# Two-layer block: adaptive norm, five attention mixers, gated output

A Trainium2 kernel in raw Bass, and a series of changes to it. Each change is traced through the code, then its result is given.

The kernel runs a setup and then a loop of `DEPTH` layers, with one instruction stream per engine ordered by hand-placed semaphores. In the setup, eight modulation weight units pass through the three-slot `ring`. For each unit the vector engine sums the first `DVE_TILES` tiles into `acc`, TensorE multiplies the remaining tiles and adds `acc` in PSUM, and `first_mod` moves the sums into `mod`. Meanwhile ScalarE squares the input into `xg`, GpSimd adds the squares, and one matmul with `fst("mean")` gives the mean from which `rb` is formed by `Ln` and `Exp`. Each layer then follows the item list `MAIN`, in which projections, attention units and modulation chunks are interleaved across the engines.

## The inputs

The reference program's inputs, by name, type and shape:

~~~text
x: float32 [1, 512, 1024]
c: float32 [1, 1024]
rms_g: float32 [2, 1024]
w_ada: float32 [2, 1024, 3072]
b_ada: float32 [2, 3072]
w_in: float32 [2, 1024, 3732]
mla_q_norm: float32 [2, 192]
mla_w_uq: float32 [2, 192, 384]
mla_kv_norm: float32 [2, 128]
mla_w_ukv: float32 [2, 128, 512]
fox_b_f: float32 [2, 4]
nsa_cmp_pos: float32 [2, 2, 32, 64]
nsa_cmp_w1: float32 [2, 2, 2048, 64]
nsa_cmp_w2: float32 [2, 2, 64, 64]
out_norm_g: float32 [2, 1024]
w_out: float32 [2, 1024, 1024]
final_g: float32 [1024]
~~~

## The kernel

This version passes the check below. Parts that the changes do not touch are left out, as marked.

~~~python
from contextlib import ExitStack
import numpy as np
import concourse.bass as bass
from concourse import mybir
F32 = mybir.dt.float32
BF16 = mybir.dt.bfloat16
ALU = mybir.AluOpType
ACT = mybir.ActivationFunctionType
AX_X = mybir.AxisListType.X
P = 128
D, SEQ, DEPTH = 1024, 512, 2
KD = D // P
NB = SEQ // P
H, HD = 4, 64
GW = H * HD
Q_LORA, KV_LORA, ROPE = 192, 128, 32
QK_W = HD + ROPE
TOPK = min(256, SEQ // 4)
CMP_LEN, CMP_STRIDE = 32, 16
N_CMP = (SEQ - CMP_LEN) // CMP_STRIDE + 1
NCP = 32
CMP_J = CMP_LEN // 2
EPS = 1e-6
MASKED = -1e30
TAKEN = -3e38
LOWEST = -2e38
F32R = mybir.dt.float32r
SPLIT = {"A1": (276, "t"), "A2": (128, "c"), "IQ": (128, "c"), "CM": (128, "c"), "FQ": (256, "c"), "FK": (256, "c"),
         "FV": (256, "t"), "GZ0": (256, "t"), "NQ": (256, "c"), "SW": (256, "cv"), "DQ": (256, "c"), "DK": (256, "c"),
         "DV": (256, "t"), "GZ1": (256, "t"), "GZ3": (256, "t"), "GZ2": (256, "t"),
         "O0": (256, "o"), "O1": (256, "o"), "O2": (256, "o"), "O3": (256, "o")}
SPLIT_NAMES = list(SPLIT)
NSP = len(SPLIT)
PIECES = 4
SLOT = KD * 256
RING = 3
N_GATE, N_SS = 4, 8
ADA_CHUNKS = 4
DVE_TILES = 6
UQ_W, UKV_W, CMPW_W = 2 * H * QK_W, 2 * GW, CMP_J * HD
assert NSP % 2 == 0
def steps_of(name):
    width, how = SPLIT[name]
    if how == "t":
        return [(name, i, "t") for i in range(NB)]
    if how == "cv":
        return [(name, 0, "c"), (name, 1, "c"), (name, 2, "v")]
    return [(name, i, "c") for i in range(width // P)]
STEPS = [s for n in SPLIT_NAMES if n[0] != "O" for s in steps_of(n)]
STEP_NO = {s: n for n, s in enumerate(STEPS)}
MIXERS = ["mla", "fox", "sel", "win", "dsa"]
UNITS = [(m, i, h) for m in MIXERS for i in range(NB) for h in range(H)]
NUN = len(UNITS)
OUT_COL = {"mla": 0, "fox": GW, "dsa": 2 * GW, "sel": 3 * GW, "win": 3 * GW}
FILLERS = SPLIT_NAMES[6:16]
PER_FILL = NUN // len(FILLERS)
CS_AT = 26
ADA_FROM = 44
CT_ORDER = [0, 1, 2, 3, 6, 7, 4, 5]
def main_items():
    items = []
    def split(c):
        return [("split", c, p) for p in range(PIECES)]
    def proj(name, part=None):
        st = steps_of(name)
        return [("proj", s, 0, KD) for s in (st if part is None else [st[part]])]
    items += [("norm",)] + split(1) + [("first",)] + split(2)
    items += proj("A2") + split(3) + [("latr",)] + proj("IQ") + split(4) + [("kvs",), ("lat",), ("foxT",)]
    items += proj("CM") + split(5) + [("blk",), ("uq",), ("ik",)]
    items += proj("FQ", 0) + [("ukv",), ("idx", 1)] + proj("FQ", 1) + split(6) + [("hid",)]
    items += proj("FK", 0) + [("idx", 2), ("mq",)] + proj("FK", 1) + [("mk",), ("idx", 3)] + split(7)
    ada_chunks = (N_GATE + N_SS) * ADA_CHUNKS
    done_chunks = 0
    turn_at = None
    top = [(r, i) for r in range(TOPK // 8) for i in range(1, NB)]
    for t in range(NUN):
        at_unit = len(items)
        items.append(("unit", t))
        name = FILLERS[t // PER_FILL]
        work = [(s, k) for s in steps_of(name) if s[2] != "v" for k in range(KD)]
        n = t % PER_FILL
        mine = work[len(work) * n // PER_FILL:len(work) * (n + 1) // PER_FILL]
# ... lines 83 to 99 left out
        for at, what in ((2, ("kc",)), (4, ("fb", 0)), (6, ("fb", 1)), (8, ("fb", 2)), (10, ("fb", 3)), (CS_AT, ("cs", 0)), (CS_AT + 1, ("cs", 1)), (CS_AT + 2, ("csoft",)), (CS_AT + 7, ("cturn",)),
                         (CS_AT + 9, ("cval", 0)), (CS_AT + 11, ("cval", 1)), (20, ("gss", 0)), (22, ("gn", 0)), (60, ("gss", 1)), (68, ("gn", 1)),
                         (70, ("gss", 3)), (76, ("gn", 3))):
            if t == at:
                items.append(what)
        if t >= ADA_FROM:
            upto = ada_chunks * (t - ADA_FROM + 1) // (NUN - ADA_FROM)
            for j in range(done_chunks, upto):
                items.append(("ada", j // ADA_CHUNKS, j % ADA_CHUNKS))
# ... lines 109 to 121 left out
MAIN = main_items()
# ... lines 123 to 134 left out
RING_UNITS = ring_order()
NR = len(RING_UNITS)
FIRST_UNITS = N_SS + 1
assert NR % RING == 0 and FIRST_UNITS % RING == 0
POS = {u: n for n, u in enumerate(RING_UNITS)}
def unit_width(u):
    kind, n = u
    if kind == "split":
        return KD * SPLIT[SPLIT_NAMES[n % NSP]][0]
    return {"uq": UQ_W, "ukv": UKV_W, "cmpk": CMPW_W, "cmpv": CMPW_W, "ada": SLOT}[kind]
WIDTHS = [unit_width(u) for u in RING_UNITS]
OFFSETS = [sum(WIDTHS[:n]) for n in range(NR + 1)]
A1_W = SPLIT["A1"][0]
FIRST_W = N_SS * SLOT + KD * A1_W
C_QL, C_IK, C_IW, C_FF, C_NG, C_KR = 0, 192, 224, 228, 232, 244
def columns(widths):
    at, out = 0, {}
    for name, w in widths:
        out[name] = (at, at + w)
        at += w
    return out, at
PR, PR_W = columns([("b_gate", KD), ("b_next", 2 * KD), ("rms_next", KD), ("out_g", KD), ("q_g", 2), ("kv_g", 1),
# ... lines 157 to 159 left out
CO, CO_W = columns([("ident", P), ("alibi", H * SEQ), ("mask", SEQ), ("cmpb", NB * H * NCP), ("cos", NB * 16),
                    ("sin", NB * 16), ("selrow", H * P)])
def program(nc, x_t, first, w_first, w_all, par, const, y_t):
    xs = nc.dram_tensor("xs", (P, KD, SEQ), F32).ap()
    with ExitStack() as ctx:
        def sb(name, shape, dt=F32):
            return ctx.enter_context(nc.sbuf_tensor(name, shape, dt))
        def sem(name):
            return ctx.enter_context(nc.semaphore(name))
# ... lines 169 to 183 left out
        acc = sb("acc", [P, 2, 256])
        rb = sb("rb", [P, SEQ])
        identb, maskb = sb("identb", [P, P], BF16), sb("maskb", [P, P], BF16)
        work = [None] + [sb(f"work{i}", [P, P * (i + 1)]) for i in range(1, NB)]
# ... lines 188 to 203 left out
        ps = ctx.enter_context(nc.psum_tensor("ps", [P, 8, 512], F32))
        MISC = 1
        flat_o = o_sb[:, :, :].rearrange("p i d -> p (i d)")
        flat_s = sz[:, :, :].rearrange("p i d -> p (i d)")
        xT = flat_s.rearrange("p (k t) -> p k t", k=KD)
        xg = flat_o.rearrange("p (k t) -> p k t", k=KD)
        q_tm = flat_o[:, 0:NB * H * QK_W].rearrange("p (i h e) -> p i h e", i=NB, h=H)
        k_tm = flat_o[:, NB * H * QK_W:2 * NB * H * QK_W].rearrange("p (i h e) -> p i h e", i=NB, h=H)
        rt = [flat_o[:, 3072 + 256 * n:3072 + 256 * n + 256].rearrange("p (i h e) -> p i h e", i=NB, h=H)
              for n in range(4)]
        qn = flat_s[:, 0:768].rearrange("p (i c) -> p i c", i=NB)
        qlT = [flat_s[:, 1280:1792], flat_s[:, 1792:2304]]
        klT = flat_s[:, 2304:2816]
        ikd = flat_s[:, 2816:3328].rearrange("p (i g c) -> p i g c", i=NB, g=H)
        pct, otmp = tm[:, :, 0:P], tm[:, :, P:P + HD]
        squares, squares_l = tm[:, 0:2, 0:P], pr_[2]
        kvsq = pr_[0]
        fcum = flat_s[0:H, 3328:3840]
        cmp2 = mk[:, 0:2, :]
        blk = mq[:, :, :].rearrange("p h t -> p (h t)")[:, 0:2 * CMP_J * N_CMP].rearrange(
            "p (s j n) -> p s j n", s=2, j=CMP_J)
        nq, sw_k = mk[:, 0:2, :], [mk[:, 2, :], mk[:, 3, :]]
        nvT = flat_s[:, 1280:1792]
        dq, dk, dv = mq[:, 0:2, :], mq[:, 2:4, :], v_tm
        rl = fb
        flat_fb = fb[:, :, :].rearrange("p h t -> p (h t)")
        ez_a, ez_b = (flat_fb[:, n:n + NB * GW].rearrange("p (i c) -> p i c", i=NB) for n in (0, NB * GW))
        ez_of = {0: o_sb[:, :, 2 * GW:3 * GW], 1: ez_a, 3: ez_b, 2: ez_a}
        sqr = [pr_[0], pr_[1]]
        sqa = pr_[2]
        def con(name):
            return cst[:, CO[name][0]:CO[name][1]]
        def par_(name):
            return prm[:, PR[name][0]:PR[name][1]]
        def fst(name):
            return prf[:, P0[name][0]:P0[name][1]]
        ident = con("ident")
        alibi = con("alibi").rearrange("p (h t) -> p h t", h=H)
        cosv = con("cos").rearrange("p (i e) -> p i e", i=NB).unsqueeze(2)
        sinv = con("sin").rearrange("p (i e) -> p i e", i=NB).unsqueeze(2)
        selrow = con("selrow").rearrange("p (h c) -> p h c", h=H)
        late, eps, one = fst("late"), fst("eps"), fst("one")
        w_loaded = [sem(f"w_loaded{n}") for n in range(RING)]
        s_hi = sem("s_hi")
        s_lo = sem("s_lo")
        w_done = sem("w_done")
        w_direct = sem("w_direct")
        w_ada = sem("w_ada")
        par_loaded, first_loaded, const_loaded = sem("par_loaded"), sem("first_loaded"), sem("const_loaded")
        x_moved = sem("x_moved")
        go = sem("go")
        setup_act, setup_dve, setup_pe, setup_sq, setup_ms = (
            sem(n) for n in ("setup_act", "setup_dve", "setup_pe", "setup_sq", "setup_ms"))
        setup_fill, setup_sum, fin_out, y_stored = sem("setup_fill"), sem("setup_sum"), sem("fin_out"), sem("y_stored")
        layer_sems = []
        def lsem(name):
            layer_sems.append(sem(name))
            return layer_sems[-1]
# ... lines 262 to 288 left out
        def linker(eng, s):
            count = [0]
            def link(ins):
                count[0] += 1
                ins.then_inc(s, 1)
                eng.wait_ge(s, count[0])
            return link
        PER_RING = 16 * (NR // RING)
        def raw(u):
            return ring[(FIRST_UNITS + POS[u]) % RING][:, 0:unit_width(u)]
        def wait_raw(eng, layer, u):
            n = FIRST_UNITS + POS[u]
            eng.wait_ge(w_loaded[n % RING], layer * PER_RING + 16 * (n // RING + 1))
        def wait_done(eng, layer, c):
            eng.wait_ge(w_done, layer * NSP + c + 1)
        def split_done(c):
            width = SPLIT[SPLIT_NAMES[c % NSP]][0]
            return [w[c % 2][:, 0:KD * width].rearrange("p (k c) -> p k c", k=KD) for w in (w_hi, w_lo)]
        def piece(c, p, view):
            n = KD * SPLIT[SPLIT_NAMES[c % NSP]][0] // PIECES
            return view[:, n * p:n * p + n]
# ... lines 310 to 319 left out
        N_PREP = sum(1 for s in STEPS if s not in filler_steps)
        def wait_step(eng, layer, s):
            if s == last_of[s[0]]:
                wait_done(eng, layer, SPLIT_NAMES.index(s[0]))
            else:
                eng.wait_ge(s_proj, sum(1 for q in STEPS[:STEP_NO[s] + 1] if q != last_of[q[0]]))
        SETUP_DVE = 1 + N_SS + 1
        block = ctx.enter_context(nc.Block())
        @block.sync
        def _(sp):
            sp.dma_start(prf[:], first).then_inc(first_loaded, 16)
            sp.dma_start(ring[0][:, 0:KD * A1_W], w_first[:, N_SS * SLOT:FIRST_W]).then_inc(w_loaded[0], 16)
            for n in range(N_SS):
                if n + 1 == RING:
# ... lines 334 to 341 left out
            def used(layer, pos):
                if pos < 0:
                    if layer == 0:
                        sp.wait_ge(setup_pe, N_SS + pos + 1)
                        return
                    layer, pos = layer - 1, NR + pos
# ... lines 348 to 350 left out
                elif kind == "ada":
                    sp.wait_ge(w_ada, N_SS + layer * (N_GATE + N_SS) + n + 1)
                else:
                    sp.wait_ge(w_direct, layer * 4 + ["uq", "ukv", "cmpk", "cmpv"].index(kind) + 1)
# ... lines 355 to 387 left out
        def _(pe):
            mm, tp = nc.tensor.matmul, nc.tensor.transpose
            free = {}
            def take(banks, *by):
                for b in dict.fromkeys(free[b] for b in banks if b in free):
                    pe.wait_ge(*b)
                for b, f in zip(banks, by * len(banks) if len(by) == 1 else by):
                    free[b] = f
            def three(out, lhs, rhs, k, start, stop):
                mm(out, lhs[0][k], rhs[0][k], start=start, stop=False)
                mm(out, lhs[0][k], rhs[1][k], start=False, stop=False)
                return mm(out, lhs[1][k], rhs[0][k], start=False, stop=stop)
# ... lines 400 to 408 left out
            def bank_out(s):
                n = SPLIT[s[0]][0] if s[2] == "t" else SEQ
                return ps[:, BANK[s], 0:n]
            def finish_step(last, s):
                last.then_inc(w_done if s == last_of[s[0]] else s_proj, 1)
# ... lines 414 to 442 left out
            def ik(layer):
                take([4], (s_ikT, 2))
                pe.wait_ge(s_ikd, 1)
                for i in range(NB):
                    last = tp(ps[:, 4, P * i:P * i + P], ikd[:, i].rearrange("p g c -> p (g c)"), ident)
                last.then_inc(s_ikp, 1)
# ... lines 449 to 462 left out
            def foxT(layer):
                take([7], (s_fcum, 1))
                pe.wait_ge(s_fls, 1)
                for i in range(NB):
                    last = tp(ps[0:H, 7, P * i:P * i + P], fls[:, i, :], ident)
                last.then_inc(s_flp, 1)
            def kvs(layer):
                take([6], (s_kvr, 1))
                pe.wait_ge(s_evac, STEP_NO[last_of["A2"]] + 1)
                for i in range(NB):
                    last = mm(ps[:, 6, i:i + 1], kvsq[:, P * i:P * i + P], one, start=True, stop=True)
                last.then_inc(s_kvs, 1)
# ... lines 475 to 493 left out
            def ukv(layer):
                wait_raw(pe, layer, ("ukv", 0))
                for i in range(NB):
                    take([4 + i], (s_ukve, i + 1))
                    last = mm(ps[:, 4 + i, :], klT[:, P * i:P * i + P], raw(("ukv", 0)), start=True, stop=True)
                    last.then_inc(s_ukv if i < NB - 1 else w_direct, 1)
# ... lines 500 to 509 left out
            def kc(layer):
                pe.wait_ge(s_hid, 2)
                mm(ps[:, MISC, 0:N_CMP], par_("w2k")[0:HD, :], hidk[:, 0:N_CMP], start=True, stop=True)
                mm(ps[:, MISC, P:P + HD], hidv[:, :, :].rearrange("p g n -> p (g n)"), par_("w2v")[0:HD, :],
                   start=True, stop=True).then_inc(s_kcp, 1)
            def heads(src, made, done):
                for h in range(H):
                    take([4 + h], (done, h + 1))
                    for i in range(NB):
                        last = tp(ps[0:QK_W, 4 + h, P * i:P * i + P], src[:, i, h, :], ident)
                    last.then_inc(made, 1)
            def mqT(layer):
                pe.wait_ge(s_rope, 1)
                heads(q_tm, s_mqp, s_mq)
            def mkT(layer):
                pe.wait_ge(s_rope, 2)
                heads(k_tm, s_mkp, s_mk)
            def fbT(layer, h):
                pe.wait_ge(s_kc, 2) if h == 0 else pe.wait_ge(s_fb, h)
                mm(ps[:, MISC, :], selrow[0:H, h, :], fcum, start=True, stop=True).then_inc(s_fbp, 1)
            def cs(layer, odd):
                if odd:
# ... lines 532 to 542 left out
            def cmp_turn(layer):
                pe.wait_ge(s_evac, STEP_NO["SW", 2, "v"] + 1)
                pe.wait_ge(s_pc, 1)
                for i in range(NB):
                    last = tp(ps[:, MISC, P * i:P * i + P], pc[:, i].rearrange("p h n -> p (h n)"), ident)
                last.then_inc(s_pctp, 1)
# ... lines 549 to 555 left out
            def scores(u):
# ... lines 557 to 586 left out
                if mask is not None:
                    for v in (u, u + 1):
                        mm(ps[:, 2 + v % 2, mask[1]:w], identb[:, :], mask[0][:, :], start=False,
                           stop=True).then_inc(s_sc, 1)
            def turn(u):
                _, i, _ = UNITS[u]
# ... lines 593 to 621 left out
            def adasum(layer, n):
# ... lines 623 to 627 left out
                for m in range(2):
                    last = mm(ps[:, MISC, m:m + 1], acc[:, n % 2, P * m:P * m + P], one, start=True, stop=True)
                last.then_inc(s_adap, 1)
            def yT(layer, k):
# ... lines 632 to 640 left out
            def out(layer, n, k0, k1):
                c = NSP - 4 + n // 2
                if k0 == 0 and n == 0:
                    pe.wait_ge(s_evac, len(STEPS))
                    pe.wait_ge(s_mod, N_GATE + N_SS)
                if k0 == 0 and n % 2 == 0:
                    pe.wait_ge(s_lo, layer * (PIECES * NSP) + PIECES * (c + 1))
                if n == 2:
                    pe.wait_ge(s_oT, KD)
                if k0 == 0 and n >= 4:
                    pe.wait_ge(s_x, n - 3)
                ws = split_done(c)
                for j in range(k0, k1):
                    k = CT_ORDER[j]
                    pe.wait_ge(s_oT, j + 1)
                    lhs = [[w[:, k, P * (n % 2):P * (n % 2) + P]] for w in ws]
                    rhs = [[h[:, k, :]] for h in (h_hi, h_lo)]
                    last = three(ps[:, n % 4, :], lhs, rhs, 0, j == 0, j == KD - 1)
                if k1 == KD:
                    last.then_inc(w_done if n % 2 else s_out, 1)
            def rms(layer):
                pe.wait_ge(s_sqa, KD - 2)
                mm(ps[:, 7, :], fst("mean"), sqa[:, :], start=True, stop=False)
                pe.wait_ge(s_sq, KD)
                mm(ps[:, 7, :], fst("mean"), sqr[(KD - 1) % 2][:, :], start=False, stop=True).then_inc(s_ms, 1)
            do = {"first": first_unit, "proj": proj, "ik": ik, "idx": idx, "foxT": foxT, "lat": lat, "kvs": kvs, "uq": uq,
                  "ukv": ukv, "hid": hid, "kc": kc, "mq": mqT, "mk": mkT, "fb": fbT, "cs": cs, "cturn": cmp_turn,
                  "cval": cmp_values, "unit": unit, "adasum": adasum, "yT": yT, "out": out, "rms": rms}
            pe.wait_ge(first_loaded, 16)
            for n in range(N_SS):
                if n == N_SS - 1:
                    pe.wait_ge(setup_sq, KD - 1)
                    mm(ps[:, 6, :], fst("mean"), xg[:, 0, :], start=True, stop=True).then_inc(setup_ms, 1)
                pe.wait_ge(w_loaded[(n + 1) % RING], 16 * ((n + 1) // RING + 1))
                pe.wait_ge(setup_dve, 1 + n)
                w = ring[(n + 1) % RING][:, 0:SLOT].rearrange("p (k c) -> p k c", k=KD)
                for m in range(2):
                    for k in range(DVE_TILES, KD):
                        mm(ps[:, 7, m:m + 1], w[:, k, P * m:P * m + P], sc[:, k:k + 1], start=k == DVE_TILES, stop=False)
                    if m == 0:
                        pe.wait_ge(w_ada, n + 1)
                    last = mm(ps[:, 7, m:m + 1], acc[:, n % 2, P * m:P * m + P], one, start=False, stop=True)
                last.then_inc(setup_pe, 1)
            pe.wait_ge(setup_dve, SETUP_DVE)
            pe.wait_ge(setup_fill, 3)
            with pe.Fori(0, DEPTH) as layer:
                for kind, *args in MAIN:
                    if kind in do:
                        do[kind](layer, *args)
                pe.sem_inc(arrived, 1)
                pe.wait_ge(go, layer + 1)
        @block.scalar
        def _(act):
            a, cp = nc.scalar.activation, nc.scalar.copy
            lo, hi = slice(0, 64), slice(64, P)
            def split(layer, c, p, wait=True):
                if wait and p == 0:
                    wait_raw(act, layer, ("split", c))
                    if c >= 2:
                        wait_done(act, layer, c - 2)
                src = raw(("split", c)) if wait else ring[0][:, :]
                cp(piece(c, p, w_hi[c % 2]), piece(c, p, src)).then_inc(s_hi, 1)
            def norm(layer):
                for k in range(KD):
                    act.wait_ge(s_xg, k + 1)
                    a(h_hi[:, k, :], xg[:, k, :], ACT.Identity, bias=mod[:, k:k + 1]).then_inc(s_hhi, 1)
            def evac(layer, s, k0, k1):
                if k1 < KD:
# ... lines 709 to 749 left out
            def first_unit(layer):
                for s in steps_of("A1"):
                    evac(layer, s, 0, KD)
            def latr(layer):
                act.wait_ge(s_fa, 1)
                link(a(fe[:, :, :], fa[:, :, :], ACT.Exp, scale=-1.0))
                a(fl[:, :, :], fe[:, :, :], ACT.Ln, bias=1.0).then_inc(s_fl, 1)
                act.wait_ge(s_gd, 1)
                a(ge[:, :, :, :], gd[:, :, :, :], ACT.Exp).then_inc(s_ge, 1)
# ... lines 759 to 761 left out
            def kvs(layer):
                act.wait_ge(s_kvs, 1)
                a(llr[:, 1, :], ps[:, 6, 0:NB], ACT.Ln, bias=eps, scale=1.0 / KV_LORA).then_inc(s_kvr, 1)
                act.wait_ge(s_kvr, 1)
                link(a(lss[:, 1, :], llr[:, 1, :], ACT.Exp, scale=-0.5))
            def ik(layer):
                act.wait_ge(s_ikp, 1)
                cp(ikr[0][:, :], ps[:, 4, :]).then_inc(s_ikh, 1)
# ... lines 770 to 776 left out
            def lat(layer):
                act.wait_ge(s_latp, 1)
                g = par_("q_g")
                a(qlT[0], ps[:, 4, :], ACT.Copy, scale=g[:, 0:1]).then_inc(s_latT, 1)
                a(qlT[1][0:64, :], ps[0:64, 5, :], ACT.Copy, scale=g[0:64, 1:2]).then_inc(s_latT, 1)
# ... lines 782 to 799 left out
            def hid(layer):
                act.wait_ge(w_direct, layer * 4 + 4)
                hp = ps[0:HD, 4, 0:2 * NCP].rearrange("p (s n) -> p s n", s=2)[:, :, 0:N_CMP]
                a(hide[:, :, 0:N_CMP], hp, ACT.Exp, scale=-1.0).then_inc(s_hide, 1)
# ... lines 804 to 810 left out
            def heads(dst, made, done):
                for h in range(H):
                    act.wait_ge(made, h + 1)
                    cp(dst[0:QK_W, h, :], ps[0:QK_W, 4 + h, :]).then_inc(done, 1)
            def fbT(layer, h):
                act.wait_ge(s_isc, H * (NB - 1))
                act.wait_ge(s_fbp, h + 1)
                cp(fb[:, h, :], ps[:, MISC, :]).then_inc(s_fb, 1)
            def csoft(layer):
                act.wait_ge(s_csub, 1)
                a(pc[:, :, :, 0:N_CMP], pc[:, :, :, 0:N_CMP], ACT.Exp).then_inc(s_cexp, 1)
            def cmp_turn(layer):
                act.wait_ge(s_pctp, 1)
                cp(pct, ps[:, MISC, :].rearrange("p (i q) -> p i q", i=NB)).then_inc(s_pct, 1)
            def unit(layer, t):
                if t < NUN:
                    w = P * (UNITS[t][1] + 1)
                    buf = pr_[t % 3][:, 0:w]
                    act.wait_ge(s_ttr, t + 1)
                    a(buf, buf, ACT.Exp, bias=nmx[:, t:t + 1], scale=-1.0, accum_out=rsum[:, t:t + 1]).then_inc(s_exp, 1)
                u = t - 2
                if 0 <= u < NUN and u % 2 == 0:
# ... lines 833 to 837 left out
            def sigmoid(layer, g):
                act.wait_ge(s_evac, STEP_NO[last_of[f"GZ{g}"]] + 1)
                link(a(ez_of[g], ez_of[g], ACT.Ln, bias=1.0))
                a(ez_of[g], ez_of[g], ACT.Exp, scale=-1.0).then_inc(s_sig, 1)
            gn_order = {0: 1, 1: 2, 3: 3, 2: 4}
            def group_norm(layer, m):
                act.wait_ge(s_norm, {0: 4, 1: 8, 3: 16, 2: 20}[m])
                for i in range(NB):
                    last = a(squares, o_sb[:, i, GW * m:GW * m + GW].rearrange("p (a b) -> p a b", a=2), ACT.Square, accum_out=gss[:, m, i:i + 1])
                    link(last)
                link(a(gln[:, m, :], gss[:, m, :], ACT.Ln, bias=eps, scale=1.0 / GW))
                a(grs[:, m, :], gln[:, m, :], ACT.Exp, scale=-0.5).then_inc(s_grs, 1)
            def yT(layer, k):
                act.wait_ge(s_yp, CT_ORDER.index(k) + 1)
                j = CT_ORDER.index(k)
                a(h_hi[:, k, :], ps[:, 2 + j % 2, :], ACT.Copy, scale=par_("out_g")[:, k:k + 1]).then_inc(s_oThi, 1)
            def x(layer, k):
                act.wait_ge(s_x, k + 1)
                if k >= 3:
                    act.wait_ge(s_sqa, k - 2)
                dst = sqa if k == 0 else sqr[k % 2]
                a(dst[:, :], xT[:, k, :], ACT.Square).then_inc(s_sq, 1)
            def rms(layer):
                act.wait_ge(s_ms, 1)
                link(a(rb[:, :], ps[:, 7, :], ACT.Ln, bias=eps))
                link(a(rb[:, :], rb[:, :], ACT.Exp, scale=-0.5))
            do = {"split": split, "norm": norm, "first": first_unit, "proj": evac, "latr": latr, "ik": ik, "idx": idx,
                  "lat": lat, "kvs": kvs, "uq": uq, "ukv": ukv, "hid": hid, "kc": kc,
                  "mq": lambda layer: heads(mq, s_mqp, s_mq), "mk": lambda layer: heads(mk, s_mkp, s_mk),
                  "fb": fbT, "csoft": csoft, "cturn": cmp_turn, "unit": unit, "sig": sigmoid, "gss": group_norm, "yT": yT, "x": x, "rms": rms}
            nc.scalar.preload_act_table_set("natural_log_exp_and_others")
            act.wait_ge(first_loaded, 16)
            a(sct[:, :], fst("c"), ACT.Exp, scale=-1.0).then_inc(setup_act, 1)
            act.wait_ge(w_loaded[0], 16)
            for p in range(PIECES):
                split(0, 0, p, wait=False)
            act.wait_ge(x_moved, 16)
            for k in range(KD):
                a(xg[:, k, :], xT[:, k, :], ACT.Square).then_inc(setup_act, 1)
            act.wait_ge(setup_ms, 1)
            a(rb[:, :], ps[:, 6, :], ACT.Ln, bias=eps).then_inc(setup_act, 1)
            act.wait_ge(setup_act, KD + 2)
            a(rb[:, :], rb[:, :], ACT.Exp, scale=-0.5).then_inc(setup_act, 1)
            act.wait_ge(setup_dve, SETUP_DVE)
            act.wait_ge(setup_fill, 3)
            with act.Fori(0, DEPTH) as layer:
                link = linker(act, a_link)
                for kind, *args in MAIN:
                    if kind in do:
                        do[kind](layer, *args)
                act.sem_inc(arrived, 1)
                act.wait_ge(go, layer + 1)
        @block.vector
        def _(dve):
            v = nc.vector
            def heads_of(ap):
                return ap.rearrange("p (h e) -> p h e", h=H)
            def norm(layer):
                for k in range(KD + 1):
                    if k < KD:
                        v.scalar_tensor_tensor(out=xg[:, k, :], in0=xT[:, k, :], scalar=gs[:, k:k + 1], in1=rb[:, :],
                                               op0=ALU.mult, op1=ALU.mult).then_inc(s_xg, 1)
                    if k:
                        dve.wait_ge(s_hhi, k)
                        v.scalar_tensor_tensor(out=h_lo[:, k - 1, :], in0=xg[:, k - 1, :], scalar=mod[:, k - 1:k],
                                               in1=h_hi[:, k - 1, :].bitcast(F32), op0=ALU.add,
                                               op1=ALU.subtract).then_inc(s_h, 1)
            def casts(layer):
                dve.wait_ge(const_loaded, 16)
                v.tensor_copy(identb[:, :], ident)
                v.tensor_copy(maskb[:, :], con("mask")[:, SEQ - P:SEQ]).then_inc(s_cast, 1)
            def latr(layer):
                dve.wait_ge(par_loaded, layer * 16 + 16)
                dve.wait_ge(s_evac, STEP_NO[last_of["A1"]] + 1)
                bf = par_("b_f").unsqueeze(1).broadcast_to([P, NB, H])
                link(v.tensor_tensor(fy[:, :, :], tm[:, :, C_FF:C_FF + H], bf, ALU.add))
                v.scalar_tensor_tensor(out=fa[:, :, :], in0=fy[:, :, :], scalar=-1.0, in1=fy[:, :, :],
                                       op0=ALU.mult, op1=ALU.max).then_inc(s_fa, 1)
                v.tensor_scalar(gd[:, :, :, :].rearrange("p i h b -> p i (h b)"), tm[:, :, C_NG:C_NG + 3 * H],
                                -1.0, 80.0, ALU.mult, ALU.min).then_inc(s_gd, 1)
                for i in range(NB):
                    link(v.tensor_tensor_reduce(squares_l[:, 0:Q_LORA], tm[:, i, 0:Q_LORA], tm[:, i, 0:Q_LORA], 1.0, 0.0,
                                                ALU.mult, ALU.add, lss[:, 0, i:i + 1]))
                dve.sem_inc(s_lss, 1)
                dve.wait_ge(x_moved, layer * (16 * (KD + 1)) + 16)
                v.tensor_copy(ikd, tm[:, :, C_IK:C_IK + 32].unsqueeze(2).broadcast_to([P, NB, H, 32])).then_inc(s_ikd, 1)
                dve.wait_ge(s_fl, 1)
                v.scalar_tensor_tensor(out=fls[:, :, :], in0=fy[:, :, :], scalar=0.0, in1=fl[:, :, :],
# ... lines 926 to 932 left out
            def ik(layer):
                dve.wait_ge(s_ikh, 1)
                v.tensor_tensor(ikr[1][:, :], ps[:, 4, :], ikr[0][:, :].bitcast(F32), ALU.subtract).then_inc(s_ikT, 1)
            def evac(layer, s, k0, k1):
                if s[0] == "IQ" and k1 == KD:
                    dve.wait_ge(s_evac, STEP_NO[s] + 1)
                    v.tensor_tensor(iqr[1][:, :], ps[:, BANK[s], :], iqr[0][:, :].bitcast(F32), ALU.subtract)\
                        .then_inc(s_ikT, 1)
            def blocks(layer):
                dve.wait_ge(s_evac, STEP_NO[last_of["CM"]] + 1)
                pos = par_("pos").rearrange("p (s j) -> p s j", s=2)
                for s in range(2):
                    src = bass.AP(tensor=cmp2[:, s, :].tensor, offset=cmp2[:, s, :].offset,
                                  ap=[cmp2[:, s, :].ap[0], [2, CMP_J], [CMP_STRIDE, N_CMP]])
                    v.tensor_tensor(blk[:, s], src, pos[:, s, :].unsqueeze(2).broadcast_to([P, CMP_J, N_CMP]),
                                    ALU.add).then_inc(s_blk, 1)
            def rope(x1, x2, y1, y2):
                cb, sb_ = cosv.broadcast_to([P, NB, H, 16]), sinv.broadcast_to([P, NB, H, 16])
# ... lines 951 to 954 left out
                v.tensor_tensor(y1, rt[0], rt[1], ALU.subtract)
                v.tensor_tensor(y2, rt[2], rt[3], ALU.add).then_inc(s_rope, 1)
            def uq(layer):
                dve.wait_ge(s_uqe, NB)
                x1, x2 = q_tm[:, :, :, HD:HD + 16], q_tm[:, :, :, HD + 16:HD + 32]
                rope(x1, x2, x1, x2)
                dve.wait_ge(s_rope, 1)
            def ukv(layer):
                k1 = tm[:, :, C_KR:C_KR + 16].unsqueeze(2).broadcast_to([P, NB, H, 16])
                k2 = tm[:, :, C_KR + 16:C_KR + 32].unsqueeze(2).broadcast_to([P, NB, H, 16])
                dve.wait_ge(s_ukve, NB)
                rope(k1, k2, k_tm[:, :, :, HD:HD + 16], k_tm[:, :, :, HD + 16:HD + 32])
            def foxT(layer):
                dve.wait_ge(s_flp, 1)
                v.tensor_tensor_scan(fcum, one[0:H, :].broadcast_to([H, SEQ]), ps[0:H, 7, :], 0.0, ALU.mult,
                                     ALU.add).then_inc(s_fcum, 1)
            def idx(layer, i):
                w = P * (i + 1)
                for h in range(H):
                    dve.wait_ge(s_relu, H * (i - 1) + h + 1)
                    before_ = con("mask")[:, SEQ - w:SEQ] if h == 0 else work[i][:, :]
                    v.scalar_tensor_tensor(out=work[i][:, :], in0=rl[:, h, 0:w],
                                           scalar=tm[:, i, C_IW + h:C_IW + h + 1], in1=before_,
                                           op0=ALU.mult, op1=ALU.add).then_inc(s_isc, 1)
                    dve.wait_ge(s_isc, H * (i - 1) + h + 1)
            def hid(layer):
# ... lines 981 to 988 left out
            def top(layer, r, i):
                n = len(tops)
                tops[r, i] = n
                if r:
                    dve.wait_ge(s_top, 2 * tops[r - 1, i] + 2)
                v.max(top8[:, i, :], work[i][:, :]).then_inc(s_top, 1)
                dve.wait_ge(s_top, 2 * n + 1)
                v.match_replace(work[i][:, :], top8[:, i, :], work[i][:, :], TAKEN).then_inc(s_top, 1)
            def select(layer):
                dve.wait_ge(s_top, 2 * len(tops))
                for i in range(1, NB):
                    v.tensor_scalar(selm[i][:, :], work[i][:, :], LOWEST, MASKED, ALU.is_gt, ALU.mult).then_inc(s_selm, 1)
# ... lines 1001 to 1028 left out
            def normalise(g):
# ... lines 1030 to 1040 left out
                if m in ("sel", "win"):
                    link(v.tensor_tensor(otmp, o, fac, ALU.mult))
                    v.tensor_tensor(heads_of(dst), heads_of(dst), otmp, ALU.add).then_inc(s_norm, 1)
                else:
                    v.tensor_tensor(heads_of(dst), o, fac, ALU.mult).then_inc(s_norm, 1)
            def unit(layer, t):
                if t < NUN:
# ... lines 1048 to 1056 left out
                    v.tensor_tensor_reduce(pr_[t % 3][:, 0:w], ps[:, 2 + t % 2, 0:w], bias, -scale, 3e38,
                                           ALU.add, ALU.min, nmx[:, t:t + 1]).then_inc(s_ttr, 1)
                u = t - 2
                if 0 <= u < NUN and u % 2 == 1:
# ... lines 1061 to 1068 left out
            def silu(layer, g):
                silus.append(g)
                dve.wait_ge(s_sig, len(silus))
                z = sz[:, :, GW * g:GW * g + GW]
                v.tensor_tensor(z, z, ez_of[g], ALU.mult).then_inc(s_silu, 1)
# ... lines 1074 to 1082 left out
            def ada_tiles(w, n, tiles, wait):
                dst = acc[:, n % 2, :]
                for k in tiles:
                    if k == 0:
                        last = v.tensor_scalar(dst, w[:, k, :], sc[:, k:k + 1], None, ALU.mult)
                    else:
                        last = v.scalar_tensor_tensor(out=dst, in0=w[:, k, :], scalar=sc[:, k:k + 1], in1=dst,
                                                      op0=ALU.mult, op1=ALU.add)
                    wait(last, k)
            def ada(layer, n, c):
# ... lines 1093 to 1097 left out
                def wait(last, k):
                    if k == KD - 1:
                        last.then_inc(w_ada, 1)
                        dve.wait_ge(w_ada, layer * (N_GATE + N_SS) + N_SS + n + 1)
                        dve.sem_inc(s_acc, 1)
                    else:
                        link(last)
                ada_tiles(raw(u).rearrange("p (k c) -> p k c", k=KD), n, (2 * c, 2 * c + 1), wait)
            def adasum(layer, n):
                dve.wait_ge(s_adap, n + 1)
                c = 2 * KD + 2 * n if n < N_GATE else 2 * (n - N_GATE)
                b = par_("b_gate")[:, 2 * n:2 * n + 2] if n < N_GATE else par_("b_next")[:, c:c + 2]
                v.tensor_tensor(mod[:, c:c + 2], ps[:, MISC, 0:2], b, ALU.add).then_inc(s_mod, 1)
                if n == N_GATE + N_SS - 1:
                    dve.wait_ge(s_mod, n + 1)
                    link(v.scalar_tensor_tensor(out=gs[:, :], in0=mod[:, KD:2 * KD], scalar=1.0, in1=par_("rms_next"),
                                                op0=ALU.add, op1=ALU.mult))
            def yT(layer, k):
                j = CT_ORDER.index(k)
                dve.wait_ge(s_oThi, j + 1)
                v.scalar_tensor_tensor(out=h_lo[:, k, :], in0=ps[:, 2 + j % 2, :], scalar=par_("out_g")[:, k:k + 1],
                                       in1=h_hi[:, k, :].bitcast(F32), op0=ALU.mult, op1=ALU.subtract).then_inc(s_oT, 1)
            def x(layer, k):
                if k % 2 == 0:
                    dve.wait_ge(s_out, k // 2 + 1)
                else:
                    wait_done(dve, layer, NSP - 4 + k // 2)
                if k == 0:
                    dve.wait_ge(x_moved, layer * (16 * (KD + 1)) + 32)
                v.scalar_tensor_tensor(out=xT[:, k, :], in0=ps[:, k % 4, :], scalar=mod[:, 2 * KD + k:2 * KD + k + 1],
                                       in1=xT[:, k, :], op0=ALU.mult, op1=ALU.add).then_inc(s_x, 1)
            do = {"norm": norm, "first": casts, "proj": evac, "latr": latr, "blk": blocks, "ik": ik, "uq": uq, "ukv": ukv, "foxT": foxT, "idx": idx,
                  "hid": hid, "top": top, "selm": select, "csoft": csoft, "cturn": cmp_turn, "cval": cmp_out,
                  "unit": unit, "silu": silu, "gn": gn, "ada": ada, "adasum": adasum, "yT": yT, "x": x}
            dve.wait_ge(first_loaded, 16)
            def first_mod(n):
                dve.wait_ge(setup_pe, n + 1)
                v.tensor_tensor(mod[:, 2 * n:2 * n + 2], ps[:, 7, 0:2], fst("b_first")[:, 2 * n:2 * n + 2],
                                ALU.add).then_inc(setup_dve, 1)
            for t in (hidv, pc, vcd):
                v.memset(t[...], 0.0).then_inc(setup_fill, 1)
            dve.wait_ge(setup_act, 1)
            v.tensor_scalar(sct[:, :], sct[:, :], 1.0, None, ALU.add).then_inc(setup_sum, 1)
            dve.wait_ge(setup_sum, 1)
            v.reciprocal(sct[:, :], sct[:, :]).then_inc(setup_sum, 1)
            dve.wait_ge(setup_sum, 2)
            v.tensor_tensor(sc[:, :], sct[:, :], fst("c"), ALU.mult).then_inc(setup_dve, 1)
            dve.wait_ge(setup_dve, 1)
            count = [2]
            for n in range(N_SS):
                dve.wait_ge(w_loaded[(n + 1) % RING], 16 * ((n + 1) // RING + 1))
                if n >= 2:
                    dve.wait_ge(setup_pe, n - 1)
                def wait(last, k):
                    if k == DVE_TILES - 1:
                        last.then_inc(w_ada, 1)
                    else:
                        count[0] += 1
                        last.then_inc(setup_sum, 1)
                        dve.wait_ge(setup_sum, count[0])
                ada_tiles(ring[(n + 1) % RING][:, 0:SLOT].rearrange("p (k c) -> p k c", k=KD), n, range(DVE_TILES), wait)
                if n:
                    first_mod(n - 1)
            first_mod(N_SS - 1)
            dve.wait_ge(setup_dve, 1 + N_SS)
            v.scalar_tensor_tensor(out=gs[:, :], in0=mod[:, KD:2 * KD], scalar=1.0, in1=fst("rms_first"),
                                   op0=ALU.add, op1=ALU.mult).then_inc(setup_dve, 1)
            dve.wait_ge(setup_dve, SETUP_DVE)
            dve.wait_ge(setup_fill, 3)
            dve.wait_ge(setup_act, KD + 3)
            with dve.Fori(0, DEPTH) as layer:
                link = linker(dve, d_link)
# ... lines 1170 to 1175 left out
            for k in range(KD):
                v.scalar_tensor_tensor(out=xT[:, k, :], in0=xT[:, k, :], scalar=fst("fin_g")[:, k:k + 1], in1=rb[:, :],
                                       op0=ALU.mult, op1=ALU.mult).then_inc(fin_out, 1)
        @block.gpsimd
        def _(pool):
            g = nc.gpsimd
            def split(layer, c, p, src=None):
                pool.wait_ge(s_hi, layer * (PIECES * NSP) + PIECES * c + p + 1)
                src = raw(("split", c)) if src is None else src
                g.tensor_tensor(piece(c, p, w_lo[c % 2]), piece(c, p, src),
                                piece(c, p, w_hi[c % 2]).bitcast(F32), ALU.subtract).then_inc(s_lo, 1)
            def x(layer, k):
                if 1 <= k < KD - 1:
                    pool.wait_ge(s_sq, k + 1)
                    if k > 1:
                        pool.wait_ge(s_sqa, k - 1)
                    g.tensor_tensor(sqa[:, :], sqa[:, :], sqr[k % 2][:, :], ALU.add).then_inc(s_sqa, 1)
            for p in range(PIECES):
                split(0, 0, p, ring[0][:, :])
            for k in range(1, KD):
                pool.wait_ge(setup_act, k + 2)
                if k > 1:
                    pool.wait_ge(setup_sq, k - 1)
                g.tensor_tensor(xg[:, 0, :], xg[:, 0, :], xg[:, k, :], ALU.add).then_inc(setup_sq, 1)
            with pool.Fori(0, DEPTH) as layer:
                for kind, *args in MAIN:
# ... lines 1202 to 1211 left out
    def put(name, a):
        a = np.asarray(a, f)
        out[:a.shape[0], CO[name][0]:CO[name][1]] = a.reshape(a.shape[0], -1)
# ... lines 1215 to 1231 left out
def _rows(w):
    return w.reshape(w.shape[0], -1, P, w.shape[-1]).transpose(0, 2, 1, 3)
def kernel(x, c, rms_g, w_ada, b_ada, w_in, mla_q_norm, mla_w_uq, mla_kv_norm, mla_w_ukv, fox_b_f,
# ... lines 1235 to 1277 left out
    def cols(a):
        return np.swapaxes(a.reshape(*a.shape[:-1], -1, P), -1, -2)
    par = np.zeros((DEPTH, P, PR_W), np.float32)
    def put(name, a):
        par[:, :a.shape[1], PR[name][0]:PR[name][1]] = a
# ... lines 1283 to 1306 left out
    aps = [nc.dram_tensor(k, v.shape, mybir.dt.from_np(v.dtype), kind="ExternalInput").ap() for k, v in arrays.items()]
    y_t = nc.dram_tensor("y_t", (P, KD, SEQ), F32, kind="ExternalOutput").ap()
# ... lines 1309 to 1313 left out
~~~

## The check

Each version is built for the chip and then run in the instruction-level simulator with its race detector on. The run must end, and the outputs must be finite and agree with the reference within bounds. A version can fail by a data race (a PSUM bank conflict among them), a semaphore race, a deadlock, NaN or inf, wrong values, a read of memory that it has not written, or a refusal by the build. The simulator fills memory that was never written with NaN and refuses most reads of bytes that still belong to an earlier tile.

## Change 1, to the kernel above

~~~diff
--- before.py
+++ after.py
@@ -36,7 +36,7 @@
 RING = 3
 N_GATE, N_SS = 4, 8
 ADA_CHUNKS = 4
-DVE_TILES = 6
+DVE_TILES = 5
 UQ_W, UKV_W, CMPW_W = 2 * H * QK_W, 2 * GW, CMP_J * HD
 assert NSP % 2 == 0
 def steps_of(name):
@@ -875,7 +875,7 @@
             for k in range(KD):
                 a(xg[:, k, :], xT[:, k, :], ACT.Square).then_inc(setup_act, 1)
             act.wait_ge(setup_ms, 1)
-            a(rb[:, :], ps[:, 6, :], ACT.Ln, bias=eps).then_inc(setup_act, 1)
+            a(rb[:, :], ps[:, 0, :], ACT.Ln, bias=eps).then_inc(setup_act, 1)
             act.wait_ge(setup_act, KD + 2)
             a(rb[:, :], rb[:, :], ACT.Exp, scale=-0.5).then_inc(setup_act, 1)
             act.wait_ge(setup_dve, SETUP_DVE)
~~~

The change lowers `DVE_TILES` from 6 to 5 and makes the setup `Ln` that fills `rb` read bank 0 of `ps` in place of bank 6. Two things are to be checked: whether the `setup_sum` and `w_ada` counts and the TensorE tile range all follow `DVE_TILES`, and whether the bank this `Ln` reads is the one written by the matmul that increments `setup_ms`.

In the setup, `wait(last, k)` increments `w_ada` when `k == DVE_TILES - 1`, now tile 4, and `setup_sum` for tiles 0 to 3. `count` rises from 2 by four per iteration, to 34. TensorE runs `range(DVE_TILES, KD)`, tiles 5 to 7, starts at tile 5, and adds `acc` after `pe.wait_ge(w_ada, n + 1)`. Five tiles plus three make eight, so the counts and the range follow the constant.

TensorE's setup loop has three matmul lines. Two write `ps[:, 7, m:m + 1]`; the third, which carries `.then_inc(setup_ms, 1)`, writes `ps[:, 6, :]`. ScalarE passes `act.wait_ge(setup_ms, 1)` and issues `a(rb[:, :], ps[:, 0, :], ACT.Ln, bias=eps)`. The layer loop comes too late to fill bank 0: this `Ln` is the tenth `setup_act` increment, DVE's `norm` follows `dve.wait_ge(setup_act, KD + 3)`, count 11, and ScalarE's `norm`, which produces `h_hi`, stands behind this `Ln` on its own queue. The `Ln` reads 512 unwritten columns of bank 0, and the mean in bank 6 goes unread.

Verdict: it reads memory that it has not written, or goes out of bounds.

Result: the version read memory that it had not written, or went out of bounds.

~~~text
RuntimeError: Attempt to read data for psum tensor ps (id: 1) accessed memory that's uninitialized
~~~

## Change 2, to the kernel above

~~~diff
--- before.py
+++ after.py
@@ -231,6 +231,8 @@
         ez_of = {0: o_sb[:, :, 2 * GW:3 * GW], 1: ez_a, 3: ez_b, 2: ez_a}
         sqr = [pr_[0], pr_[1]]
         sqa = pr_[2]
+        def first_sums(n):
+            return ps[:, 4 + 2 * (n % 2):6 + 2 * (n % 2), 0:1]
         def con(name):
             return cst[:, CO[name][0]:CO[name][1]]
         def par_(name):
@@ -668,18 +670,19 @@
                   "cval": cmp_values, "unit": unit, "adasum": adasum, "yT": yT, "out": out, "rms": rms}
             pe.wait_ge(first_loaded, 16)
             for n in range(N_SS):
-                if n == N_SS - 1:
+                if n == N_SS - 2:
                     pe.wait_ge(setup_sq, KD - 1)
-                    mm(ps[:, 6, :], fst("mean"), xg[:, 0, :], start=True, stop=True).then_inc(setup_ms, 1)
+                    mm(ps[:, 0, :], fst("mean"), xg[:, 0, :], start=True, stop=True).then_inc(setup_ms, 1)
                 pe.wait_ge(w_loaded[(n + 1) % RING], 16 * ((n + 1) // RING + 1))
-                pe.wait_ge(setup_dve, 1 + n)
+                pe.wait_ge(setup_dve, max(1, n))
                 w = ring[(n + 1) % RING][:, 0:SLOT].rearrange("p (k c) -> p k c", k=KD)
                 for m in range(2):
                     for k in range(DVE_TILES, KD):
-                        mm(ps[:, 7, m:m + 1], w[:, k, P * m:P * m + P], sc[:, k:k + 1], start=k == DVE_TILES, stop=False)
-                    if m == 0:
-                        pe.wait_ge(w_ada, n + 1)
-                    last = mm(ps[:, 7, m:m + 1], acc[:, n % 2, P * m:P * m + P], one, start=False, stop=True)
+                        mm(first_sums(n)[:, m, :], w[:, k, P * m:P * m + P], sc[:, k:k + 1], start=k == DVE_TILES,
+                           stop=False)
+                pe.wait_ge(w_ada, n + 1)
+                for m in range(2):
+                    last = mm(first_sums(n)[:, m, :], acc[:, n % 2, P * m:P * m + P], one, start=False, stop=True)
                 last.then_inc(setup_pe, 1)
             pe.wait_ge(setup_dve, SETUP_DVE)
             pe.wait_ge(setup_fill, 3)
@@ -875,7 +878,7 @@
             for k in range(KD):
                 a(xg[:, k, :], xT[:, k, :], ACT.Square).then_inc(setup_act, 1)
             act.wait_ge(setup_ms, 1)
-            a(rb[:, :], ps[:, 6, :], ACT.Ln, bias=eps).then_inc(setup_act, 1)
+            a(rb[:, :], ps[:, 0, :], ACT.Ln, bias=eps).then_inc(setup_act, 1)
             act.wait_ge(setup_act, KD + 2)
             a(rb[:, :], rb[:, :], ACT.Exp, scale=-0.5).then_inc(setup_act, 1)
             act.wait_ge(setup_dve, SETUP_DVE)
@@ -1132,8 +1135,8 @@
             dve.wait_ge(first_loaded, 16)
             def first_mod(n):
                 dve.wait_ge(setup_pe, n + 1)
-                v.tensor_tensor(mod[:, 2 * n:2 * n + 2], ps[:, 7, 0:2], fst("b_first")[:, 2 * n:2 * n + 2],
-                                ALU.add).then_inc(setup_dve, 1)
+                v.tensor_tensor(mod[:, 2 * n:2 * n + 2].unsqueeze(2), first_sums(n),
+                                fst("b_first")[:, 2 * n:2 * n + 2].unsqueeze(2), ALU.add).then_inc(setup_dve, 1)
             for t in (hidv, pc, vcd):
                 v.memset(t[...], 0.0).then_inc(setup_fill, 1)
             dve.wait_ge(setup_act, 1)
~~~

The change alternates the setup sums between two bank pairs through `first_sums`, moves the mean matmul to bank 0 one iteration earlier, and relaxes the `setup_dve` wait. Two things are to be checked: whether `max(1, n)` on `setup_dve` guarantees that `first_mod(n - 2)` has read a pair before its reuse, and whether each `start=True` clears no sum still open in another column's bank.

`setup_dve` reaches 1 when `sc` is written, and `first_mod(j)` raises it to j + 2. At iteration n of 2 or more, the wait on `max(1, n)` therefore needs `first_mod(n - 2)`, the reader of the same bank pair. Iterations 0 and 1 need only `sc`, since their pairs are fresh. `first_mod(n - 2)` itself waits for `setup_pe` at n - 1, which iteration n - 2 supplies, so the waits run backward in n and close no circle.

`first_sums(n)[:, m, :]` is column 0 of bank 4 + m for even n and of bank 6 + m for odd n. Both groups stay open across `pe.wait_ge(w_ada, n + 1)`. The Trainium skill's page "PSUM — Partial Sum Buffer" says a first matmul clears the written-bits of its whole 2 KiB bank. The two groups lie in different banks, so neither start clears the other, and each `acc` matmul adds. The mean goes to bank 0, outside 4 to 7, and `Ln` reads all 512 of its columns there after `setup_ms`.

Verdict: it passes the check.

Result: the version passed the check.

## Change 3, on top of change 2

~~~diff
--- before.py
+++ after.py
@@ -36,7 +36,7 @@
 RING = 3
 N_GATE, N_SS = 4, 8
 ADA_CHUNKS = 4
-DVE_TILES = 6
+DVE_TILES = 5
 UQ_W, UKV_W, CMPW_W = 2 * H * QK_W, 2 * GW, CMP_J * HD
 assert NSP % 2 == 0
 def steps_of(name):
~~~

The change lowers `DVE_TILES` from 6 to 5, which moves one of the eight setup tiles per iteration from the vector engine to TensorE. Two things are to be checked: whether the `setup_sum` waits and the single `w_ada` increment per iteration still match the shorter `ada_tiles` chain, and whether the matmuls into `first_sums(n)` cover tile 5 and start each group there.

`ada_tiles` runs over `range(DVE_TILES)`, now k = 0 to 4. In `wait`, k = 0 to 3 each raise `count[0]`, increment `setup_sum` and wait for that count; k = 4 equals `DVE_TILES - 1` and increments `w_ada`. `count` begins at 2, the two increments of the `sct` steps, so iteration n waits for 4n + 3 to 4n + 6, and the eight iterations end at 34 waits' worth and 34 increments. `w_ada` gains one per iteration, 8 in all, the `N_SS` that the layer loop's `ada` wait adds in.

For each m, TensorE's `range(DVE_TILES, KD)` gives k = 5, 6 and 7, and `start=k == DVE_TILES` is true at 5 alone. The `acc` matmul then adds tiles 0 to 4 after `pe.wait_ge(w_ada, n + 1)`, so every tile enters once. `setup_pe` is incremented by the last matmul. Matmuls complete in program order (the Trainium skill, "TensorE: Matmul & The Clock Gate"), so that increment covers the tile 5 products too, and `first_mod(n)` reads two finished columns.

Verdict: it passes the check.

Result: the version passed the check.
